# A change to a kernel

A Trainium2 kernel in Tile. Each change is traced through the code before it is run; then its result is given, and at the end why.

## The inputs

From the reference program:

~~~python
D_MODEL = 1024
BATCH = 1
SEQ = 256
DEPTH = 2
DEC_BATCH = 8
DEC_SEQ = 1
PAST_LEN = 2048
PAGE_SIZE = 128
N_EVEN = (DEPTH + 1) // 2
N_ODD = DEPTH // 2
GLA_HEADS = 4
GLA_DV = D_MODEL // 8
GLA_DK = GLA_DV // 2
GLA_RANK = 16
GLA_TAU = 16.0
GLA_CHUNK = 64
GLA_QK = GLA_HEADS * GLA_DK
GLA_V = GLA_HEADS * GLA_DV
SG_HEADS = 4
SG_CHUNK = 128
SG_WIDTH = D_MODEL // 2
SG_DH = SG_WIDTH // SG_HEADS
CONV_WIDTH = D_MODEL // 2
CONV_K = 31
CONV_BUF = CONV_K - 1
POOL_WIDTH = D_MODEL // 2
POOL_WINDOWS = (2, 4, 8, 16)
POOL_GROUPS = 4
POOL_DG = POOL_WIDTH // POOL_GROUPS
POOL_BUF = 15
D_FF = 2816
EPS = 1e-6
EVEN_IN = 2 * GLA_QK + 2 * GLA_V + GLA_RANK + 2 * SG_WIDTH
EVEN_MIX = GLA_V + SG_WIDTH
EVEN_SPLITS = (GLA_QK, 2 * GLA_QK, 2 * GLA_QK + GLA_V, 2 * GLA_QK + 2 * GLA_V,
               2 * GLA_QK + 2 * GLA_V + GLA_RANK, 2 * GLA_QK + 2 * GLA_V + GLA_RANK + SG_WIDTH)
ODD_IN = 2 * CONV_WIDTH + POOL_WIDTH
ODD_MIX = CONV_WIDTH + POOL_WIDTH
~~~

The reference program's inputs, by name, type and shape:

~~~text
x_prompt: float32 [1, 256, 1024]
x_sample: float32 [8, 1, 1024]
state_gla: float32 [1, 8, 4, 64, 128]
state_conv: float32 [1, 8, 30, 512]
state_pool: float32 [1, 8, 15, 512]
norm_g: float32 [2, 3, 1024]
ff_in: float32 [2, 2, 1024, 5632]
ff_out: float32 [2, 2, 2816, 1024]
ev_w_in: float32 [1, 1024, 2576]
ev_w_gate: float32 [1, 16, 256]
ev_b_gate: float32 [1, 256]
ev_gla_g: float32 [1, 4, 128]
ev_sg_ln_g: float32 [1, 512]
ev_sg_ln_b: float32 [1, 512]
ev_sg_w: float32 [1, 4, 128, 128]
ev_sg_b: float32 [1, 4, 128]
ev_w_out: float32 [1, 1024, 1024]
od_w_in: float32 [1, 1024, 1536]
od_conv_w: float32 [1, 31, 512]
od_conv_b: float32 [1, 512]
od_ln_g: float32 [1, 512]
od_ln_b: float32 [1, 512]
od_pool_w: float32 [1, 4, 128, 128]
od_pool_scale: float32 [1, 512]
od_w_out: float32 [1, 1024, 1024]
norm_f: float32 [1024]
~~~

## The kernel

This version passes the check below. Parts that the changes do not touch are left out, as marked.

~~~python
from contextlib import ExitStack
import numpy as np
import concourse.bacc as bacc
import concourse.bass as bass
import concourse.tile as tile
from concourse import mybir
from concourse._compat import with_exitstack
from concourse.bass_utils import run_bass_kernel_spmd
F32 = mybir.dt.float32
F32R = mybir.dt.float32r
I32 = mybir.dt.int32
AF = mybir.ActivationFunctionType
ALU = mybir.AluOpType
AX = mybir.AxisListType
PSUM = bass.MemoryType.PSUM
DRAM = bass.MemoryType.DRAM
P = 128
D = 1024
KT = D // P
SEQ = 256
NB = 8
T = SEQ + NB
# ... lines 23 to 42 left out
    return [(cols[c][0], k, cols[c][1], cols[c][2]) for c, k in col_steps(len(cols), KT, lead)]
def even_in_cols():
    w = ("ev_in",)
    cols = [(w, 1536, 16)]
    cols += [(w, 256 + P * i, P) for i in range(2)]
    cols += [(w, P * i, P) for i in range(2)]
    cols += [(w, 512 + P * i, P) for i in range(4)]
    cols += [(w, 2064 + P * i, P) for i in range(4)]
# ... lines 51 to 57 stand in the diff
    cols = pools[:POOL_FIRST]
    for i in range(4):
        cols += [(w, P * i, P), (w, 512 + P * i, P)]
    return cols + pools[POOL_FIRST:]
OUT_GROUPS = {"ev_out": ((0, 1, 2, 3, 4, 5), (6,), (7,)), "od_out": ((0, 1, 2, 4, 5, 3), (6,), (7,))}
OUT_KS = {"ev_out": ((4, 5, 6, 7), (0, 1, 2, 3)), "od_out": ((7, 6, 5, 4), (0, 1, 2, 3))}
FIRST_BLOCK, OUT_BLOCK = {"ev_out": 1, "od_out": 6}, 3
def blocks(g, n):
# ... lines 66 to 80 left out
            order += col_order(even_in_cols())
            order += out_order(("ev_out",))
        else:
            order += col_order(odd_in_cols())
            order += out_order(("od_out",))
        order += col_order(ff_in_cols(l, 1)) + ff_out_order(l, 1)
    return order
ORDER = weight_order()
# ... lines 89 to 96 stand in the diff
V_NF = 48
V_GLA = 56
V_CB = 60
V_LG = 64
V_LB = 68
V_PS = 72
V_CW = 76
V_W00 = V_CW + 4 * 31
NV = V_W00 + 4
# ... lines 106 to 110 left out
def host_consts():
    c = np.zeros((P, NC_), np.float32)
    c[:, C_ID:C_ID + P] = np.eye(P)
    s = np.arange(P)[:, None]
    t = np.arange(64)[None, :]
    s64 = s % 64
    for li, h in enumerate(LEVELS[:6]):
        same = (s64 // (2 * h)) == (t // (2 * h))
# ... lines 119 to 121 left out
    tt = np.arange(P)[None, :]
    c[:, C_TRI:C_TRI + P] = s <= tt
    for i in range(4):
        win = 2 << i
        c[:, C_CORR + 16 * i:C_CORR + 16 * (i + 1)] = win / np.minimum(np.arange(16) + 1, win)
    m = np.zeros((P, NM), np.float32)
    m[:, 0:P] = s <= tt
    for li, h in enumerate(LEVELS):
        mid = (tt // (2 * h)) * 2 * h + h
        up = (tt // h) % 2 == 1
        e = np.where(up, (s >= mid) & (s <= tt), (s > tt) & (s < mid))
# ... lines 133 to 137 left out
def trunk(ctx, tc, a, o):
    nc = tc.nc
    uses = {}
    class Buffers:
        def __init__(self, pool, bufs):
            self.pool, self.bufs, self.names = pool, bufs, {}
        def tile(self, shape, dtype, tag=None, name=None, bufs=None):
            if tag is None:
                return self.pool.tile(shape, dtype, name=name)
            n = bufs or self.bufs
            t = self.pool.tile(shape, dtype, tag=tag, name=name, bufs=n)
            names = self.names.setdefault(tag, [])
            if len(names) >= n:
                old = uses.pop(names[-n], None)
                if old:
                    uses[t.tensor.name] = [(0, P, 0, 1 << 20, max(u[4] for u in old), "free", True)]
            names.append(t.tensor.name)
            return t
    def pool(on, name, bufs=1, **kw):
        return Buffers(on.enter_context(tc.tile_pool(name=name, bufs=bufs, **kw)), bufs)
# ... lines 158 to 164 left out
    psm = pool(ctx, "psm", 4, space=PSUM)
    ps1 = pool(ctx, "ps1", 2, space=PSUM)
    ps2 = pool(ctx, "ps2", 1, space=PSUM)
# ... lines 168 to 174 left out
    vec = cst.tile([P, NV], F32, name="vec")
    nc.sync.dma_start(vec, a["vecs"])
    xall = act.tile([P, KT, T], F32, name="x")
    x = [xall[:, k, :] for k in range(KT)]
    con = cst.tile([P, NC_], F32, name="con")
    ident = con[:, C_ID:C_ID + P]
    class Clock:
        now = 0.0
        credit = 0.0
    SEM = 130.0
# ... lines 185 to 191 stand in the diff
    cur = {"slots": False, "chain": False, "rate": 300.0, "table": AF.Silu}
    DELAY = {("dve", "dve"): 127.0, ("act", "act"): 143.0, ("dve", "act"): 128.0, ("act", "dve"): 142.0,
             ("dve", "pe"): 250.0, ("act", "pe"): 260.0, ("pe", "dve"): 196.0, ("pe", "act"): 196.0,
             ("pe", "pe"): 0.0}
    TABLES = (AF.Silu, AF.Sigmoid, AF.Exp, AF.Ln, AF.Gelu_apprx_tanh)
    def width(ap):
        n = 1
# ... lines 199 to 206 left out
    def arrive(ap, at):
        name, p0, p1, lo, hi = span(ap)
        uses.setdefault(name, []).append((p0, p1, lo, hi, at, "dma", True))
# ... lines 210 to 225 left out
    def pe_run(ins, out, lhsT, rhs, cost):
        tc.keep_in_program_order(ins)
        t = Clock.now
        Clock.now = run_at("pe", t, out, (lhsT, rhs), cost)
        return Clock.now - t
    def product(out, lhsT, rhs, start, stop):
        n = width(rhs)
        if rhs.dtype == F32R:
            cost = n / 2.4 + 3.0
        else:
            cost = max(n * 4 / 2.4, 214.0) if lhsT.ap[0][1] > 64 else max(n * 4 / 2.4, 110.0)
            if lhsT.ap[0][1] == 64 and n == 64:
                cost = 40.0
        return pe_run(nc.tensor.matmul(out, lhsT=lhsT, rhs=rhs, start=start, stop=stop), out, lhsT, rhs, cost)
    def matmul(out, lhsT, rhs, start=True, stop=True):
        Clock.credit -= product(out, lhsT, rhs, start, stop)
# ... lines 242 to 247 stand in the diff
        def __init__(self, eng, key):
            self.eng, self.key = eng, key
        def __getattr__(self, name):
            f = getattr(self.eng, name)
            def call(*args, **kw):
                ins = tc.keep_in_program_order(f(*args, **kw))
                aps = [v for v in list(args) + list(kw.values()) if hasattr(v, "shape")]
# ... lines 255 to 257 left out
                if self.key == "act":
# ... lines 259 to 263 left out
                elif self.key == "pool":
# ... lines 265 to 272 left out
                E[self.key] = run_at(self.key, E[self.key], out, aps, t)
                return ins
            return call
    V, A, G = Engine(nc.vector, "dve"), Engine(nc.scalar, "act"), Engine(nc.gpsimd, "pool")
    def produce(name, at=None):
        avail[name] = Clock.now if at is None else at
    def need(*names):
        for n in names:
            while n not in avail or avail[n] > Clock.now:
                yield 50.0
# ... lines 283 to 285 left out
    def do(eng, *fs, after=0.0):
        while E[eng] > Clock.now + SLACK[eng] or after > Clock.now + 200.0:
            yield 50.0
        for f in fs:
            f()
        return E[eng] + SEM
    def until(t):
        while t > Clock.now - 50.0:
            yield 50.0
    def acquire(lock, n=1):
        while sum(t <= Clock.now for t in locks[lock]) < n:
            yield 50.0
        locks[lock].sort()
        del locks[lock][:n]
    def release(lock, at=0.0):
        if lock is not None:
            locks[lock].append(at)
    def idle():
        t = Clock.now
        Clock.credit = cur["rate"]
# ... lines 306 to 310 left out
    def take(lock):
        n = 0
        while not locks[lock]:
# ... lines 314 to 316 left out
        locks[lock].remove(min(locks[lock]))
    def slot():
        while Clock.credit <= 0.0:
            cur["slots"] = True
            yield 0.001
    def spawn(*gs):
        for g in gs:
            gens.append([g, 0.0])
# ... lines 325 to 345 left out
    def tick():
        Clock.credit = min(Clock.credit + cur["rate"], cur["rate"])
# ... lines 348 to 360 left out
    def load_chunk(issue=True):
# ... lines 362 to 365 left out
        if issue:
            tc.keep_in_program_order(nc.sync.dma_start(r[:, :n * P], a["wts"][c, :, :n * P]))
            raw_at[c] = max([Clock.now] + [u[4] for u in uses.get(r.tensor.name, ())]) + 4200.0
            arrive(r, raw_at[c])
    def split_hi(q=0, parts=1):
# ... lines 371 to 374 left out
        sl = slice(q * w, (q + 1) * w)
        A.activation(his[h][:, sl], raw[h][:, sl], AF.Copy)
# ... lines 377 to 379 left out
    def split_lo(q=0, parts=1):
# ... lines 381 to 384 left out
        sl = slice(q * w, (q + 1) * w)
# ... lines 386 to 390 left out
    def start():
# ... lines 392 to 394 left out
        at = 3650.0
        for what, i, q in (("x", 0, 2), ("w", 0, 0), ("w", 0, 1), ("x", 2, 4), ("w", 1, 0), ("x", 4, 6), ("w", 1, 1),
                           ("w", 2, 0), ("x", 6, 8), ("w", 2, 1), ("w", 3, 0), ("w", 3, 1)):
            if what == "x":
                nc.sync.dma_start(xall[:, i:q], a["xt"][:, i:q])
                arrive(xall[:, i:q], at)
            else:
                sl = slice(q * n, (q + 1) * n)
                nc.sync.dma_start(raw[i][:, sl], a["wts"][i, :, sl])
                raw_at[i] = at
                arrive(raw[i][:, sl], at)
            at += 740.0
        nc.sync.dma_start(con, a["consts"])
        arrive(con, at + 400.0)
        sqs = [tmp.tile([P, T], F32, tag="acc", name="start_acc", bufs=1)] + [tmp.tile([P, T], F32, tag=("sq", "rt", "gg", "sa")[k // 2], name=f"start_sq{k}")
                              for k in range(1, KT)]
        for what, k in (("x", 0), ("w", 0), ("x", 1), ("w", 1), ("x", 2), ("s", 1), ("w", 0), ("x", 3), ("x", 4),
                        ("w", 1), ("x", 5), ("w", 0), ("x", 6), ("s", 3), ("w", 1), ("x", 7), ("s", 5), ("s", 7)):
            if what == "x":
                g = vec[:, V_NG + k:V_NG + k + 1]
                xh[k] = part(act, f"start_xh{k}", f"xh{k}")
                xl[k] = part(act, f"start_xl{k}", f"xl{k}")
                A.activation(xh[k], x[k], AF.Copy, scale=g)
# ... lines 418 to 420 left out
            elif what == "s":
                A.activation(sqs[k], x[k], AF.Square)
# ... lines 423 to 431 left out
        cur["acc"] = [sqs[0], sqs[1]]
# ... lines 433 to 453 left out
    def wmm(ps, key, src, want, start, stop):
        if want not in avail:
            finish(want)
        xh, xl = src()
        hi, lo = next_tile(key)
# ... lines 459 to 462 left out
    def mm_psum(name):
        return psm.tile([P, 512], F32, tag="mm", name=name)
    def s1_psum(name):
        return ps1.tile([P, 512], F32, tag="s1", name=name)
# ... lines 467 to 483 left out
        V.scalar_tensor_tensor(out=t, in0=t, scalar=-10.0 / 3.0, in1=t, op0=ALU.add, op1=ALU.mult)
        V.scalar_tensor_tensor(out=y, in0=t, scalar=5.0, in1=y, op0=ALU.add, op1=ALU.mult)
        V.tensor_mul(t, y, y)
        V.scalar_tensor_tensor(out=t, in0=t, scalar=-0.0263671875, in1=v, op0=ALU.mult, op1=ALU.mult)
        V.scalar_tensor_tensor(out=y, in0=t, scalar=0.5625, in1=y, op0=ALU.add, op1=ALU.mult)
    def tok_blocks():
        return ((0, 0, P), (1, P, P), (2, 2 * P, NB))
    def bcast_cols(dst, r, col0, stride):
        for b, t0, n in tok_blocks():
            c = col0 + b * stride
            matmul(dst[:, t0:t0 + n], r[0:n, c:c + 1].to_broadcast([n, P]), ident[0:n, 0:n])
    def tok_sums(ps, src, col0, stride):
        srcs = src if isinstance(src, list) else [src]
# ... lines 497 to 507 left out
    def feed(k, gcol, name):
        h = part(act, f"{name}_xh{k}", f"xh{k}")
        l = part(act, f"{name}_xl{k}", f"xl{k}")
        g = vec[:, gcol + k:gcol + k + 1]
        t = yield from do("act", lambda: A.activation(h, x[k], AF.Copy, scale=g))
# ... lines 513 to 516 left out
    def squares(k, name):
        if k == 0:
            cur["acc"] = tmp.tile([P, T], F32, tag="acc", name=f"{name}_acc", bufs=1)
            yield from do("act", lambda: A.activation(cur["acc"], x[k], AF.Square))
        else:
            yield from acquire("sq")
            sq = tmp.tile([P, T], F32, tag="sq", name=f"{name}_sq{k}")
            t = yield from do("act", lambda: A.activation(sq, x[k], AF.Square))
# ... lines 525 to 528 left out
            t = yield from do("dve", lambda: V.tensor_add(cur["acc"], cur["acc"], sq), after=t)
# ... lines 530 to 532 left out
    def norm(name, src):
        yield from need(f"{src}_acc{KT - 1}")
        yield from acquire("s1")
        ps = s1_psum(f"{name}_ss")
        tok_sums(ps, cur["acc"], 0, 1)
        got = {}
        t = yield from do("dve", lambda: got.update(v=mean_eps(ps, 1, D, f"{name}_v")), after=Clock.now)
        release("s1", t)
        t = yield from do("dve", lambda: got.update(r=rsqrt(got["v"], 3, name)))
        yield from until(t)
        yield from acquire("s1")
        pb = s1_psum(f"{name}_pb")
        bcast_cols(pb, got["r"], 0, 1)
        rb = cur["rb"] = tmp.tile([P, T], F32, tag="rb", name=f"{name}_rb", bufs=1)
# ... lines 547 to 550 left out
    def columns(cols, evac, tag, src, lead=0):
        ps = {}
        waiting = []
        spawn_first(norm(tag, src))
        for ci, k in col_steps(len(cols), KT, lead):
            if k == 0:
                if lead and ci in (4, 5):
                    if ci == 4:
                        take("s2")
                        both = ps2.tile([P, 1024], F32, tag="s2", name=f"{tag}_c45")
# ... lines 561 to 575 left out
    def resid(m, ps, rb, gcol, name, lock="mm"):
# ... lines 577 to 595 left out
    def split_act(src, hi, lo, scale=None, after=0.0):
# ... lines 597 to 604 left out
    def swiglu(l, i, src, next_g, after=None):
        name = f"ff{l}{i}"
        with ExitStack() as on:
            gp = pool(on, f"g{l}{i}")
            if G_PAD[l, i]:
                gp.tile([P, G_PAD[l, i]], F32, name=f"{name}_pad")
# ... lines 611 to 647 left out
    def mixer_out(w, yh, yl, next_g, name):
        ps = {}
        first, second = OUT_KS[w]
        for g in OUT_GROUPS[w]:
            for ms in blocks(g, FIRST_BLOCK[w]):
                for k in first:
                    for m in ms:
                        if k == first[0] and m in (4, 5):
                            if m == 4:
                                take("s2")
                                both = ps2.tile([P, 1024], F32, tag="s2", name=f"{name}_o45")
# ... lines 659 to 672 left out
    def even_mixer(src, next_g):
        with ExitStack() as on:
# ... lines 675 to 701 left out
            w0 = ev.tile([P, 4, NB], F32, name="w0")
# ... lines 703 to 721 left out
            def gate():
# ... lines 723 to 731 left out
                both = evb.tile([P, 1024], F32, tag="big", name="gate_e")
# ... lines 733 to 779 left out
                ps = ps2.tile([P, 1024], F32, tag="s2", name=f"ex{p}{b}")
# ... lines 781 to 785 left out
                e = evb.tile([P, 8, P], F32, tag="big", name=f"e{p}{b}")
# ... lines 787 to 790 left out
                xk = evb.tile([P, 8, P], F32, tag="big", name=f"xk{p}{b}")
                xq = evb.tile([P, 8, P], F32, tag="big", name=f"xq{p}{b}")
# ... lines 793 to 801 left out
            def scores(p, b):
                yield from need(f"xk{p}{b}")
                yield from acquire("s2")
                ps = ps2.tile([P, 2, 512], F32, tag="s2", name=f"sc{p}{b}")
# ... lines 806 to 809 left out
                for lev in range(7):
                    for h2, r in halves:
                        for c in range(2):
                            cs = slice(c * 64, c * 64 + 64)
# ... lines 814 to 837 left out
            def cross(p):
                yield from need(f"xk{p}0", f"xk{p}1")
                yield from acquire("s1", 2)
                yield from slot()
                both = [s1_psum(f"cr{p}{h2}") for h2 in range(2)]
                for h2, ps in enumerate(both):
                    r = slice(h2 * 64, h2 * 64 + 64)
                    matmul(ps[:, :P], XK[p, 0][r, 7, :], XQ[p, 1][r, 0, :])
                for h2, ps in enumerate(both):
                    pb = PB[2 * p + h2] = ev.tile([P, P], F32, tag=f"pb{p}{h2}", name=f"pb{p}{h2}")
                    t = yield from do("act", lambda: A.copy(pb, ps[:, :P]), after=Clock.now)
                    release("s1", t)
                produce(f"pb{p}", t)
                yield from need(f"sc{p}0", f"sc{p}1")
                for _ in range(4):
                    release("big")
            ksE = ev.tile([P, 2, 256], F32, name="ksE")
            def suffixes():
                yield from need("la", "ktok")
                yield from acquire("s1")
                yield from slot()
                ps = s1_psum("ks")
                for b in range(2):
# ... lines 861 to 864 left out
                    for lt, bb in terms:
                        for src in (la_h, la_l):
                            matmul(ps[:, b * 256:(b + 1) * 256], lt, src[:, bb * 256:(bb + 1) * 256],
                                   n == 0, n == 2 * len(terms) - 1)
                            n += 1
                t = yield from do("act", lambda: A.activation(ksE.rearrange("p b d -> p (b d)"), ps, AF.Exp,
                                                              scale=1.0 / 16), after=Clock.now)
                release("s1", t)
# ... lines 873 to 875 left out
            def final_state():
                yield from need("ksE", "vtok0", "vtok1")
                yield from acquire("s1")
                yield from slot()
                ps = s1_psum("fs")
                for h in range(4):
                    r = slice((h % 2) * 64, (h % 2) * 64 + 64)
                    cs = slice((h // 2) * P, (h // 2 + 1) * P)
                    for b in range(2):
                        matmul(ps[r, cs], ksE[:, b, h * 64:(h + 1) * 64], vtok[b][:, h * P:(h + 1) * P], b == 0, b == 1)
                fs = ev.tile([P, 256], F32, name="fs_sb")
                t = yield from do("act", lambda: A.copy(fs, ps[:, :256]), after=Clock.now)
                release("s1", t)
                nc.gpsimd.dma_start(o["gla_p"], fs)
            def sample_load(p):
                yield from need("vtok2", "xk11")
                yield from acquire("big")
                S[p] = evb.tile([P, NB, P], F32, tag="big", name=f"S{p}")
                nc.gpsimd.dma_start(S[p], a["sgla"][:, p])
                arrive(S[p], Clock.now + 5000.0)
                produce(f"S{p}", Clock.now + 5000.0)
            def sample_state(p):
                yield from need(f"S{p}", "os")
                yield from acquire("big")
                vb = evb.tile([P, NB, P], F32, tag="big", name=f"vb{p}")
                src = vbd.rearrange("b (p h d) -> p h b d", p=2, h=2)
                for h2 in range(2):
                    nc.gpsimd.dma_start(vb[h2 * 64:(h2 + 1) * 64], src[p, h2].partition_broadcast(64))
                arrive(vb, Clock.now + 6000.0)
                yield 6000.0
                t = [0.0] * NB
                for b0 in (0, 4):
                    for b in range(b0, b0 + 4):
                        t[b] = yield from do("act", lambda: A.activation(S[p][:, b], S[p][:, b], AF.Copy,
                                                                         scale=sa[:, p * NB + b:p * NB + b + 1]))
                for b in range(NB):
                    yield from do("dve", lambda: V.scalar_tensor_tensor(
                        out=S[p][:, b], in0=vb[:, b], scalar=kT[p][:, SEQ + b:SEQ + b + 1], in1=S[p][:, b],
                        op0=ALU.mult, op1=ALU.add), after=t[b])
                release("big")
                release("big", E["dve"] + 4000.0)
                nc.gpsimd.dma_start(o["gla_s"][:, p], S[p])
            def sample_q():
                yield from need("sa", "q0", "q1", "k0", "k1")
                halves = [(p, h2, slice(h2 * 64, h2 * 64 + 64)) for p in range(2) for h2 in range(2)]
                yield from do("dve", *[lambda p=p, h2=h2, r=r: V.tensor_mul(
                    qbd[r, p, :, h2], qT[p][r, SEQ:T], sa[r, p * NB:(p + 1) * NB]) for p, h2, r in halves])
                t = yield from do("dve", *[lambda p=p, h2=h2, r=r: V.tensor_mul(
                    qk[r, p, h2, :], qT[p][r, SEQ:T], kT[p][r, SEQ:T]) for p, h2, r in halves])
# ... lines 925 to 929 left out
            def readout(p):
                yield from need(f"pt{p}0", f"pt{p}1", f"pb{p}", "vtok0", "vtok1", "vln0", "vln1", "vln2")
                oT = out_tile()
                yield from acquire("s1")
                yield from slot()
                ps = s1_psum(f"o{p}")
                for h2 in range(2):
                    h = 2 * p + h2
                    hs = slice(h * P, (h + 1) * P)
# ... lines 939 to 942 left out
                    yield from slot()
                t = yield from do("act", lambda: A.copy(oT[:, 2 * p:2 * p + 2, 0:SEQ],
                                                        ps.rearrange("p (h t) -> p h t", h=2)), after=Clock.now)
                release("s1", t)
                produce(f"o{p}", t)
            def readout_sample():
                yield from need("S0", "S1", "qs", "vln0", "vln1", "vln2", "v3")
                oT = out_tile()
                yield from acquire("s1")
                ps = s1_psum("os")
                yield from slot()
                matmul(ps[:, 32:64], mat[:, 9 * P:10 * P].bitcast(F32), qk.rearrange("p a h b -> p (a h b)"))
                for p in range(2):
                    for b in range(NB):
                        yield from slot()
                        c = (p * NB + b) * 2
                        matmul(ps[:, c:c + 2], S[p][:, b, :], qbd[:, p, b, :])
                t = yield from do("dve", *[lambda h=h: V.tensor_mul(
                    oT[:, h, SEQ:T], vT[h][:, SEQ:T], ps[:, 32 + h * NB:32 + (h + 1) * NB]) for h in range(4)],
                    *[lambda p=p: V.tensor_add(
                        oT[:, 2 * p:2 * p + 2, SEQ:T], oT[:, 2 * p:2 * p + 2, SEQ:T],
                        ps[:, p * 16:(p + 1) * 16].rearrange("p (b h) -> p h b", h=2)) for p in range(2)],
                    after=Clock.now)
                release("s1", t)
                produce("os", t)
            def onorm():
                yield from need("os")
                sq = []
                for h in range(4):
                    yield from need(f"o{h // 2}")
# ... lines 973 to 975 left out
                    t = yield from do("act", lambda: A.activation(sq[h], osum["o"][:, h], AF.Square))
                yield from until(t)
                yield from acquire("s1")
                yield from slot()
                ps = s1_psum("osum")
                for h in range(4):
                    quarter(ps[32 * h:32 * h + 32, :T], mat[:, 9 * P:9 * P + 32].bitcast(F32), sq[h], True, True, h)
# ... lines 983 to 987 left out
                release("s1", t)
# ... lines 989 to 993 left out
            def oscale(h):
                yield from need("or", f"r{h}")
                oT = osum["o"]
                t = yield from do("dve", lambda: V.scalar_tensor_tensor(
                    out=oT[:, h], in0=oT[:, h], scalar=vec[:, V_GLA + h:V_GLA + h + 1], in1=rT[h],
                    op0=ALU.mult, op1=ALU.mult))
                produce(f"og{h}", t)
            def out_parts(name, i0, *after):
                yield from need(*after)
                yield from acquire("big", 2)
                hi = evb.tile([P, 4, T], F32R, tag="big", name=f"{name}h")
                lo = evb.tile([P, 4, T], F32R, tag="big", name=f"{name}l")
# ... lines 1006 to 1008 left out
            def oout(p):
                yield from need(f"og{2 * p}", f"og{2 * p + 1}", "oa")
                yield from acquire("s1", 2)
                yield from slot()
                pbs = []
                for h in (2 * p, 2 * p + 1):
                    q = slice(32 * h, 32 * h + 32)
                    pbs.append((h, s1_psum(f"ob{h}")))
                    matmul(pbs[-1][1][:, :T], ident[q, 32 * h:32 * h + 1].to_broadcast([32, P]), osum["r"][q])
# ... lines 1018 to 1020 left out
                for h, pb in pbs:
# ... lines 1022 to 1024 left out
                    release("s1", t)
                    spawn(osplit(h, m, t))
# ... lines 1027 to 1030 left out
            def lnorm():
# ... lines 1032 to 1041 left out
                for b, _, n in tok_blocks():
                    yield from need(f"vln{b}")
# ... lines 1044 to 1057 left out
            def mixed(h):
                yield from need("ln", f"u{h}", "ob")
                hs = slice(h * P, (h + 1) * P)
                yield from acquire("s1")
                yield from slot()
                ps = s1_psum(f"mx{h}")
                for b in range(2):
                    matmul(ps[:, b * P:(b + 1) * P], vln[b][:, hs], wst[:, h, :])
                matmul(ps[:, SEQ:T], vln[2][:, hs], w0[:, h, :])
                yield from acquire("oo")
                m = ev2.tile([P, T], F32, tag="oo", name=f"mxt{h}")
                t = yield from do("dve", lambda: V.tensor_add(
                    m[:, 0:SEQ].rearrange("p (b t) -> p b t", b=2), ps[:, 0:SEQ].rearrange("p (b t) -> p b t", b=2),
                    sgb[:, h, :].unsqueeze(1).to_broadcast([P, 2, P])),
                    lambda: V.tensor_scalar(m[:, SEQ:T], ps[:, SEQ:T], sgb[:, h, 0:1], None, op0=ALU.add),
                    lambda: V.tensor_mul(m, m, uT[h]), after=Clock.now)
                release("s1", t)
# ... lines 1075 to 1077 left out
            def to_dram():
                yield from need("vtok2")
                nc.gpsimd.dma_start(vbd, vtok[2])
                produce("vbd")
            def scaled(dst, src):
                t = yield from do("dve", lambda: V.tensor_mul(dst, src, cur["rb"]))
                release("mm")
                return t
            def evac(ci, ps):
                rb = cur["rb"]
                src = ps[:, :T]
                if ci == 0:
                    t = yield from do("dve", lambda: V.tensor_mul(zT[0:16, :], ps[0:16, :T], rb[0:16]))
                    release("mm")
                    produce("z", t)
                elif ci < 3:
                    t = yield from scaled(kT[ci - 1], src)
                    produce(f"k{ci - 1}", t)
                elif ci < 5:
                    p = ci - 3
                    t = yield from do("dve", lambda: V.scalar_tensor_tensor(
                        out=qT[p], in0=src, scalar=64 ** -0.5, in1=rb, op0=ALU.mult, op1=ALU.mult))
                    release("mm")
                    produce(f"q{p}", t)
                elif ci < 9:
                    h = ci - 5
                    vT[h] = ev.tile([P, T], F32, tag=f"vg{h}", name=f"vT{h}")
                    t = yield from scaled(vT[h], src)
                    produce(f"v{h}", t)
                elif ci < 13:
                    h = ci - 9
                    t = yield from scaled(gv[:, h], src)
                    yield from need("ex11", "exks")
                    t = yield from do("act", lambda: A.activation(gv[:, h], gv[:, h], AF.Gelu_apprx_tanh), after=t)
                    produce(f"g{h}", t)
                elif ci < 17:
                    h = ci - 13
                    t = yield from scaled(uT[h], src)
                    yield from need("ex11", "exks")
                    t = yield from do("act", lambda: A.activation(uT[h], uT[h], AF.Gelu_apprx_tanh), after=t)
                    produce(f"u{h}", t)
                else:
                    h = ci - 17
                    t = yield from scaled(rT[h], src)
                    t = yield from do("act", lambda: A.activation(rT[h], rT[h], AF.Silu), after=t)
# ... lines 1123 to 1125 left out
            spawn(gate())
            for p in range(2):
                spawn(exponents(p, 0), exponents(p, 1), scores(p, 0), scores(p, 1), cross(p))
            spawn(k_tok(), suffixes())
            spawn(*[tok_layout(vtok[b], vT, b, vs, f"vtok{b}") for b in (2, 0, 1)], to_dram())
            spawn(sample_q(), sample_load(0), sample_load(1))
            spawn(*[tok_layout(vln[b][0:tok_blocks()[b][2]], [gv[:, i] for i in range(4)], b, gs, f"vln{b}") for b in range(3)])
            spawn(lnorm(), readout_sample(), readout(0), readout(1), onorm(), final_state())
            spawn(out_parts("ob", 4, "S0", "S1"), out_parts("oa", 0, "or"), *[mixed(h) for h in range(4)])
            for p in range(2):
                spawn(oscale(2 * p), oscale(2 * p + 1), oout(p))
            spawn(sample_state(0), sample_state(1))
# ... lines 1138 to 1148 stand in the diff
            xs = od.tile([P, 4, NB, 16], F32, name="xs")
            nc.gpsimd.dma_start(xs, a["spool"])
            pw = od.tile([P, 4, P], F32, name="pw")
            nc.gpsimd.dma_start(pw, a["poolw"])
            for i in range(4):
                nc.gpsimd.memset(gp[i][:, 0:30], 0.0)
                nc.gpsimd.memset(gp[i][:, 30 + SEQ:], 0.0)
                nc.gpsimd.memset(xp[i][:, 0:15], 0.0)
            cv = [od.tile([P, T], F32, name=f"cv{i}") for i in range(4)]
            oneN = od.tile([P, P], F32, name="oneN")
            nc.gpsimd.memset(oneN, 1.0 / 512)
            yh, yl = [None] * 8, [None] * 8
# ... lines 1161 to 1184 stand in the diff
                        out, src = late.pop(0)
                        tc.keep_in_program_order(nc.gpsimd.dma_start(out, src))
                        n += 1
# ... lines 1188 to 1205 stand in the diff
                pr = od2.tile([P, NB, 31], F32, tag="pr", name=f"pr{i}")
                V.tensor_mul(pr, gs[:, i], vec[:, w0:w0 + 31].unsqueeze(1).to_broadcast([P, NB, 31]))
                V.tensor_reduce(out=cv[i][:, SEQ:T], in_=pr, op=ALU.add, axis=AX.X)
                V.tensor_scalar(cv[i][:, SEQ:T], cv[i][:, SEQ:T], vec[:, V_CB + i:V_CB + i + 1], None, op0=ALU.add)
            def pooled(i, rb, ps):
                win = 2 << i
                yield from do("dve", lambda: V.tensor_mul(xp[i][:, 15:15 + SEQ], ps[:, 0:SEQ], rb[:, 0:SEQ]),
                              lambda: V.tensor_mul(xs[:, i, :, 15], ps[:, SEQ:T], rb[:, SEQ:T]))
                late.append((o["pool_p"][:, i], xp[i][:, SEQ:SEQ + 15]))
                if i == 0:
                    late.append((o["pool_s"], xs))
                release("mm")
                yield from acquire("pool")
                yield from acquire("pd")
                pd = pds[i] = od2.tile([P, T], F32, tag="pd", name=f"pd{i}")
                s, n = xp[i], 1
                while n < win:
                    w = od.tile([P, 15 + SEQ], F32, tag=f"pw{n % 3}", name=f"pw{i}_{n}")
                    yield from do("dve", lambda: V.tensor_add(w[:, 2 * n - 1:], s[:, 2 * n - 1:],
                                                              s[:, n - 1:15 + SEQ - n]))
                    s, n = w, 2 * n
                ss = sml.tile([P, NB], F32, tag="pss", name=f"pss{i}")
                t = yield from do(
                    "dve",
                    lambda: V.tensor_mul(s[:, 15:31], s[:, 15:31], con[:, C_CORR + 16 * i:C_CORR + 16 * (i + 1)]),
                    lambda: V.scalar_tensor_tensor(out=pd[:, 0:SEQ], in0=s[:, 15:15 + SEQ], scalar=1.0 / win,
                                                   in1=xp[i][:, 15:15 + SEQ], op0=ALU.mult, op1=ALU.subtract),
                    lambda: V.tensor_reduce(out=ss, in_=xs[:, i, :, 16 - win:16], op=ALU.add, axis=AX.X),
                    lambda: V.scalar_tensor_tensor(out=pd[:, SEQ:T], in0=ss, scalar=1.0 / win, in1=xs[:, i, :, 15],
# ... lines 1235 to 1237 left out
            def pool_mm(i):
                yield from need(f"pd{i}")
                yield from acquire("s1")
                yield from slot()
                pp = s1_psum(f"pp{i}")
                matmul(pp[:, :T], pw[:, i, :], pds[i])
                release("pd")
                t = yield from split_act(pp[:, :T], yh[4 + i], yl[4 + i], scale=vec[:, V_PS + i:V_PS + i + 1],
                                         after=Clock.now)
                release("s1", t)
                produce(f"od_y{4 + i}", t)
            def evac(ci, ps):
                rb = cur["rb"]
                ci -= POOL_FIRST
                if 0 <= ci < 8:
                    i = ci // 2
                    if ci % 2 == 0:
                        yield from acquire("ta")
                        keep[i] = tmp.tile([P, T], F32, tag="ta", name=f"ga{i}")
                        t = yield from do("dve", lambda: V.tensor_mul(keep[i], ps[:, :T], rb))
                        release("mm")
                        produce(f"ga{i}", t)
                    else:
                        yield from need(f"ga{i}")
                        yield from acquire("sa")
                        yield from acquire("gg")
                        g = tmp.tile([P, T], F32, tag="sa", name=f"gt{i}")
                        t = yield from do("dve", lambda: V.tensor_mul(g, ps[:, :T], rb))
# ... lines 1266 to 1273 stand in the diff
                                          after=t)
                        release("ta")
                        release("gg")
                        produce(f"glu{i}", t)
                        yield from until(t)
                        late.append((o["conv_p"][:, i], gp[i][:, SEQ:SEQ + 30]))
                        yield from do("dve", lambda: conv_sample(i))
                        if i == 3:
                            late.append((o["conv_s"], gs))
                else:
                    yield from pooled(3 - POOL_FIRST - ci if ci < 0 else 11 - POOL_FIRST - ci, rb, ps)
            def mean():
                yield from need("cd0", "cd1", "cd2")
                yield from acquire("rt")
                some = tmp.tile([P, T], F32, tag="rt", name="cvsum")
                t = yield from do("dve", lambda: V.tensor_add(some, cv[0], cv[1]),
                                  lambda: V.tensor_add(some, some, cv[2]))
                yield from until(t)
                yield from need("cd3")
                yield from acquire("s1")
                mu = s1_psum("mu")
                matmul(mu[:, :T], oneN, some, True, False)
                matmul(mu[:, :T], oneN, cv[3], False, True)
                release("rt")
                t = yield from do("dve", *[lambda i=i: V.tensor_sub(cv[i], cv[i], mu[:, :T]) for i in range(4)],
                                  after=Clock.now)
                release("s1", t)
                yield from acquire("sq", 2)
                yield from acquire("rt", 2)
                sq = [tmp.tile([P, T], F32, tag=("sq", "rt")[i // 2], name=f"csq{i}") for i in range(4)]
                t = yield from do("act", *[lambda i=i: A.activation(sq[i], cv[i], AF.Square) for i in range(4)])
                t = yield from do("dve", lambda: V.tensor_add(sq[0], sq[0], sq[1]),
                                  lambda: V.tensor_add(sq[2], sq[2], sq[3]),
                                  lambda: V.tensor_add(sq[0], sq[0], sq[2]))
                yield from until(t)
                yield from acquire("s1")
                vs = s1_psum("cvar")
                tok_sums(vs, sq[0], 0, 1)
                for lock in ("sq", "sq", "rt", "rt"):
                    release(lock)
                got = {}
                t = yield from do("dve", lambda: got.update(v=mean_eps(vs, 1, 512, "cvv")), after=Clock.now)
                release("s1", t)
                t = yield from do("dve", lambda: got.update(r=rsqrt(got["v"], 3, "cv")))
                yield from until(t)
                yield from acquire("s1")
                pb = s1_psum("cvb")
                bcast_cols(pb, got["r"], 0, 1)
                for i in range(4):
                    yield from acquire("ta")
                    c = tmp.tile([P, T], F32, tag="ta", name=f"cn{i}")
                    t = yield from do("dve", lambda: V.tensor_mul(c, cv[i], pb[:, :T]), after=Clock.now)
                    spawn(silu(i, c, t))
                release("s1", t)
            def silu(i, c, t):
                yield from acquire("gg")
                s = tmp.tile([P, T], F32, tag="gg", name=f"cs{i}")
                t = yield from do("act", lambda: A.activation(s, c, AF.Silu, scale=vec[:, V_LG + i:V_LG + i + 1],
                                                              bias=vec[:, V_LB + i:V_LB + i + 1]), after=t)
                release("ta")
# ... lines 1334 to 1340 stand in the diff
    for i in range(WARM):
        wp = s1_psum(f"warm{i}")
        matmul(wp[:, :256], warm[:, :P], warm)
    start()
    swiglu(0, 0, "start", V_NG + 8)
# ... lines 1346 to 1369 stand in the diff
        def scaled(m):
            yield from need(f"ff11n_x{m}")
            yield from do("act", lambda: A.activation(yt[:, m], x[m], AF.Copy, scale=vec[:, V_NF + m:V_NF + m + 1]))
            produce(f"yt{m}")
        got = {}
        def first_sums():
            yield from need(f"ff11n_acc{KT - 2}")
            yield from acquire("s1")
            yield from slot()
            ps = s1_psum("fin_s6")
            tok_sums(ps, cur["acc"], 0, 1)
            t = yield from do("dve", lambda: got.update(v=mean_eps(ps, 1, D, "fin_v")), after=Clock.now)
            release("s1", t)
        spawn(first_sums())
        swiglu(1, 1, "odn", None, after=scaled)
        v6 = got["v"]
        ps = s1_psum("fin_ss")
# ... lines 1387 to 1390 left out
        V.scalar_tensor_tensor(out=v6[:, 0:2], in0=ps[:, 0:2], scalar=1.0 / D, in1=v6[:, 0:2], op0=ALU.mult, op1=ALU.add)
        V.scalar_tensor_tensor(out=v6[0:NB, 2:3], in0=ps[0:NB, 2:3], scalar=1.0 / D, in1=v6[0:NB, 2:3],
                               op0=ALU.mult, op1=ALU.add)
# ... lines 1394 to 1396 left out
        pb = s1_psum("fin_pb")
        bcast_cols(pb, r, 0, 1)
        finish(*[f"yt{m}" for m in range(KT)])
        for m, n, q in ((0, 1, nc.sync), (1, 1, nc.scalar), (2, 2, nc.sync), (4, 2, nc.scalar), (6, 2, nc.sync)):
            V.tensor_mul(yt[:, m:m + n], yt[:, m:m + n], pb[:, :T].unsqueeze(1).to_broadcast([P, n, T]))
            q.dma_start(o["y"][:, m:m + n], yt[:, m:m + n])
def pack_inputs(inp):
    f = {k: np.asarray(v) for k, v in inp.items()}
# ... lines 1405 to 1410 left out
    wts = np.zeros((NCHUNK, P, CT, P), np.float32)
    for n, (w, k, c0, nc_) in enumerate(ORDER):
        wts[n // CT, :, n % CT, :nc_] = mats[w][k * P:(k + 1) * P, c0:c0 + nc_]
    def cols(v):
        return v.reshape(-1, P).T
    vec = np.zeros((P, NV), np.float32)
    vec[:, V_NG:V_NG + 48] = cols(f["norm_g"])
    vec[:, V_NF:V_NF + 8] = cols(f["norm_f"])
    vec[:, V_GLA:V_GLA + 4] = cols(f["ev_gla_g"])
    vec[:, V_CB:V_CB + 4] = cols(f["od_conv_b"])
    vec[:, V_LG:V_LG + 4] = cols(f["od_ln_g"])
    vec[:, V_LB:V_LB + 4] = cols(f["od_ln_b"])
    vec[:, V_PS:V_PS + 4] = cols(f["od_pool_scale"])
    vec[:, V_CW:V_CW + 124] = f["od_conv_w"][0].reshape(31, 4, P).transpose(2, 1, 0).reshape(P, 124)
    vec[:, V_W00:V_W00 + 4] = f["ev_sg_w"][0, :, 0, 0][None, :]
    xt = np.concatenate([f["x_prompt"][0], f["x_sample"][:, 0]], axis=0)
# ... lines 1427 to 1436 stand in the diff
        "wts": wts.reshape(NCHUNK, P, CT * P),
        "vecs": vec,
        "xt": xt.T.reshape(KT, P, T).transpose(1, 0, 2),
        "consts": consts,
        "mats": m,
        "wgate": np.concatenate([f["ev_w_gate"][0], f["ev_b_gate"]], axis=0),
        "sgla": f["state_gla"][0].reshape(NB, 2, 2, 64, P).transpose(2, 3, 1, 0, 4).reshape(P, 2, NB, P),
        "lnrows": np.concatenate([f["ev_sg_ln_g"], f["ev_sg_ln_b"]], axis=0),
        "sgb": f["ev_sg_b"][0],
# ... lines 1446 to 1452 stand in the diff
OUTS = {
    "y": (P, KT, T),
    "gla_p": (P, 256),
    "gla_s": (P, 2, NB, P),
    "sgv_p": (P, 512),
    "sgv_s": (NB, 512),
    "conv_p": (P, 4, 30),
# ... lines 1460 to 1463 left out
def unpack(r):
    y = r["y"].transpose(2, 1, 0).reshape(T, D)
    gp = r["gla_p"].reshape(2, 64, 2, P).transpose(2, 0, 1, 3).reshape(4, 64, P)
    gs = r["gla_s"].reshape(2, 64, 2, NB, P).transpose(3, 2, 0, 1, 4).reshape(NB, 4, 64, P)
    out = (
        y[:SEQ][None],
        y[SEQ:T][:, None],
        gp[None, None],
# ... lines 1472 to 1474 left out
        r["conv_p"].transpose(2, 1, 0).reshape(30, 512)[None, None],
        r["conv_s"][..., 1:].transpose(2, 3, 1, 0).reshape(NB, 30, 512)[None],
        r["pool_p"].transpose(2, 1, 0).reshape(15, 512)[None, None],
        r["pool_s"][..., 1:].transpose(2, 3, 1, 0).reshape(NB, 15, 512)[None],
    )
    return tuple(np.ascontiguousarray(v) for v in out)
# ... lines 1481 to 1489 left out
~~~

## The check

Each version is built for the chip and then run in the instruction-level simulator with its race detector on. The run must end, and the outputs must be finite and agree with the reference within bounds. A version can fail by a data race, a semaphore race, a deadlock, NaN or inf, wrong values, a read of memory that it has not written, or a refusal by the build. The simulator fills memory that was never written with NaN and refuses most reads of bytes that still belong to an earlier tile. Tile gives a tile its slot at its first write; tiles of one tag take their slots in the order in which the code first writes them, while other ready work may be reordered; a deadlock over slots is found when the kernel is built.

## Change 1, to the kernel above

~~~diff
--- before.py
+++ after.py
@@ -51,7 +51,7 @@
     cols += [(w, 1552 + P * i, P) for i in range(4)]
     cols += [(w, 1024 + P * i, P) for i in range(4)]
     return cols
-POOL_FIRST = 2
+POOL_FIRST = 1
 def odd_in_cols():
     w = ("od_in",)
     pools = [(w, 1024 + P * i, P) for i in (3, 2, 1, 0)]
@@ -89,8 +89,7 @@
 NTILE = len(ORDER)
 NHALF = NTILE // HT
 NCHUNK = (NTILE + CT - 1) // CT
-TAPS, QUADS = 31, 8
-WIN = 4 * (QUADS - 1) + SEQ
+TAPS = 31
 G_PAD = {(0, 0): 48, (0, 1): 16, (1, 0): 16, (1, 1): 48}
 WARM = 5
 V_NG = 0
@@ -185,7 +184,7 @@
     SLACK = {"dve": 400.0, "act": 400.0}
     E = {"dve": 0.0, "act": 0.0, "pool": 0.0}
     gens, avail = [], {}
-    locks = {"s1": [0.0] * 2, "s2": [0.0], "mm": [0.0] * 4, "rr": [0.0] * 4, "pool": [0.0], "big": [0.0] * 6,
+    locks = {"s1": [0.0] * 2, "s2": [0.0], "mm": [0.0] * 4, "rr": [0.0] * 2, "pool": [0.0], "big": [0.0] * 6,
              "msk": [0.0], "pr": [0.0] * 2}
     for t in ("ta", "sa", "gg", "rt", "sq", "oo", "osq", "pds", "pd"):
         locks[t] = [0.0] * 2
@@ -242,6 +241,8 @@
     def quarter(out, lhsT, rhs, start, stop, j):
         cost = 27.0 if j else SEQ * 4 / 2.4 + 3.0
         Clock.credit -= pe_run(nc.tensor.matmul(out, lhsT=lhsT, rhs=rhs, start=start, stop=stop), out, lhsT, rhs, cost)
+    def sixteenth(out, lhsT, rhs, start, stop):
+        Clock.credit -= pe_run(nc.tensor.matmul(out, lhsT=lhsT, rhs=rhs, start=start, stop=stop), out, lhsT, rhs, 29.0)
     def transpose(out, src):
         Clock.credit -= pe_run(nc.tensor.transpose(out, src, ident), out, src, ident, 107.0)
     class Engine:
@@ -1138,11 +1139,10 @@
             columns(even_in_cols(), evac, "evin", src)
             finish(*[f"ev_y{i}" for i in OUT_KS["ev_out"][0]])
             mixer_out("ev_out", yh, yl, next_g, "ev")
-    def odd_mixer(src, next_g, dg):
+    def odd_mixer(src, next_g, dg, eye):
         with ExitStack() as on:
-            od, od2, odd = pool(on, "od"), pool(on, "od2", 2), pool(on, "odd", space=DRAM)
+            od, od2 = pool(on, "od"), pool(on, "od2", 2)
             gp = [od.tile([P, 32 + SEQ], F32, name=f"gp{i}") for i in range(4)]
-            gd = [odd.tile([P, 32 + SEQ], F32, name=f"gd{i}") for i in range(4)]
             gs = od.tile([P, 4, NB, 31], F32, name="gs")
             nc.gpsimd.dma_start(gs, a["sconv"])
             xp = [od.tile([P, 15 + SEQ], F32, name=f"xp{i}") for i in range(4)]
@@ -1161,24 +1161,9 @@
             od.tile([P, 16], F32, name="od_pad")
             for i in range(8):
                 yh[i], yl[i] = part(od, f"oyh{i}"), part(od, f"oyl{i}")
-            keep, shifted, pds = {}, {}, {}
-            TO_DRAM, SHIFT = 3500.0, 10600.0
+            keep, pds = {}, {}
             late = []
-            def shifts(i):
-                yield from need(f"glu{i}")
-                tc.keep_in_program_order(nc.gpsimd.dma_start(gd[i], gp[i]))
-                t = Clock.now
-                yield from acquire("rr")
-                yield from until(t + TO_DRAM)
-                rr = shifted[i] = od2.tile([P, 4, WIN], F32, tag="rr", name=f"rr{i}", bufs=4)
-                for s in range(4):
-                    tc.keep_in_program_order(nc.gpsimd.dma_start(
-                        rr[32 * s:32 * s + 32], gd[i].rearrange("(j c) t -> c j t", c=32)[:, :, s:s + WIN]))
-                arrive(rr, t + SHIFT)
-                produce(f"shift{i}", t + SHIFT)
-                produce(f"asked{i}")
             def outputs():
-                yield from need("asked3")
                 n = 0
                 while n < 10:
                     if late:
@@ -1188,18 +1173,32 @@
                     else:
                         yield 50.0
             def conv(i):
-                yield from need(f"shift{i}", "glu_in")
+                yield from need(f"glu{i}")
                 yield from acquire("s2")
-                ps = ps2.tile([P, 1024], F32, tag="s2", name=f"conv{i}")
-                for q in range(QUADS):
-                    for j in range(4):
-                        quarter(ps[32 * j:32 * j + 32, 0:SEQ], dg[i][:, q, j], shifted[i][:, j, 4 * q:4 * q + SEQ],
-                                q == 0, q == QUADS - 1, j)
+                yield from slot()
+                ps = ps2.tile([P, 4, SEQ], F32, tag="s2", name=f"conv{i}")
+                pairs = [(j, (j + s) % 4) for s in range(4) for j in range(4)]
+                for q in range(0, TAPS, 4):
+                    for j, n in pairs if q else sorted(pairs, key=lambda v: v[0] % 2):
+                        if q + n < TAPS:
+                            r = slice(32 * j, 32 * j + 32)
+                            sixteenth(ps[32 * n:32 * n + 32, j, :], dg[i][r, q + n], gp[i][r, q + n:q + n + SEQ],
+                                      q == 0 and j % 2 == 0, q + n + 4 >= TAPS)
+                yield from acquire("rr")
+                rr = od2.tile([P, 4, SEQ], F32, tag="rr", name=f"rr{i}")
+                t = yield from do("act", lambda: A.copy(rr, ps), after=Clock.now)
+                release("s2", t)
+                yield from until(t)
+                yield from acquire("s1")
+                yield from slot()
+                cs = s1_psum(f"cs{i}")
+                for j in range(4):
+                    quarter(cs[32 * j:32 * j + 32, 0:SEQ], eye, rr[:, j], True, True, j)
                 release("rr")
                 acc = cv[i][:, 0:SEQ]
-                t = yield from do("act", lambda: A.activation(acc, ps[:, 0:SEQ], AF.Identity,
+                t = yield from do("act", lambda: A.activation(acc, cs[:, 0:SEQ], AF.Identity,
                                                               bias=vec[:, V_CB + i:V_CB + i + 1]), after=Clock.now)
-                release("s2", t)
+                release("s1", t)
                 produce(f"cd{i}", t)
             def conv_sample(i):
                 w0 = V_CW + 31 * i
@@ -1266,8 +1265,6 @@
                         release("mm")
                         s = tmp.tile([P, T], F32, tag="gg", name=f"sg{i}")
                         t = yield from do("act", lambda: A.activation(s, g, AF.Sigmoid), after=t)
-                        if i == 3:
-                            produce("glu_in")
                         release("sa")
                         t = yield from do("dve", lambda: V.tensor_mul(gp[i][:, 30:30 + SEQ], keep[i][:, :SEQ], s[:, :SEQ]),
                                           lambda: V.tensor_mul(gs[:, i, :, 30], keep[i][:, SEQ:T], s[:, SEQ:T]),
@@ -1334,7 +1331,7 @@
                 t = yield from split_act(s, yh[i], yl[i], after=t)
                 release("gg")
                 produce(f"od_y{i}", t)
-            spawn(*[shifts(i) for i in range(4)], outputs(), mean(), *[pool_mm(i) for i in (3, 2, 1, 0)],
+            spawn(outputs(), mean(), *[pool_mm(i) for i in (3, 2, 1, 0)],
                   *[conv(i) for i in range(4)])
             columns(odd_in_cols(), evac, "odin", src)
             mixer_out("od_out", yh, yl, next_g, "od")
@@ -1346,24 +1343,24 @@
     even_mixer("ff00n", V_NG + 16)
     with ExitStack() as on:
         dgp = pool(on, "dg")
-        cw = dgp.tile([P, 4 * QUADS * 4 + 32], F32, name="cw")
-        nc.gpsimd.dma_start(cw, a["convw"])
-        n = QUADS * 4
-        dg = [dgp.tile([P, QUADS, 4, 32], F32, name=f"dg{i}") for i in range(4)]
+        eye = dgp.tile([P, 32], F32, name="eye")
+        nc.gpsimd.dma_start(eye, a["eye"])
+        dg = [dgp.tile([P, TAPS, 32], F32, name=f"dg{i}") for i in range(4)]
         def side():
             yield 5000.0
-            eye = cw[:, 4 * n:].unsqueeze(1).to_broadcast([P, 16, 32])
             for i in range(4):
-                for q in range(0, QUADS, 4):
+                for q, n in ((0, 16), (16, TAPS - 16)):
                     yield 3500.0
-                    w = cw[:, i * n + 4 * q:i * n + 4 * q + 16].unsqueeze(2).to_broadcast([P, 16, 32])
-                    yield from do("dve", lambda: V.tensor_mul(dg[i][:, q:q + 4].rearrange("p q j c -> p (q j) c"), eye, w))
+                    w0 = V_CW + TAPS * i + q
+                    w = vec[:, w0:w0 + n].unsqueeze(2).to_broadcast([P, n, 32])
+                    yield from do("dve", lambda: V.tensor_mul(dg[i][:, q:q + n],
+                                                              eye.unsqueeze(1).to_broadcast([P, n, 32]), w))
             produce("diag")
         spawn(side())
         swiglu(0, 1, "evn", V_NG + 24)
         swiglu(1, 0, "ff01n", V_NG + 32)
         finish("diag")
-        odd_mixer("ff10n", V_NG + 40, dg)
+        odd_mixer("ff10n", V_NG + 40, dg, eye)
     with ExitStack() as on:
         fin = pool(on, "fin")
         yt = fin.tile([P, KT, T], F32, name="yt")
@@ -1427,10 +1424,6 @@
     consts, m = host_consts()
     sconv = np.zeros((P, 4, NB, 31), np.float32)
     sconv[..., :30] = f["state_conv"][0].reshape(NB, 30, 4, P).transpose(3, 2, 0, 1)
-    taps = np.zeros((4 * QUADS, 4, 4, 32), np.float32)
-    taps[:TAPS] = f["od_conv_w"][0].reshape(TAPS, 4, 4, 32)
-    taps = taps.reshape(QUADS, 4, 4, 4, 32).transpose(1, 4, 2, 0, 3).reshape(P, 4 * QUADS * 4)
-    convw = np.concatenate([taps, np.tile(np.eye(32, dtype=np.float32), (4, 1))], axis=1)
     spool = np.zeros((P, 4, NB, 16), np.float32)
     spool[..., :15] = f["state_pool"][0].reshape(NB, 15, 4, P).transpose(3, 2, 0, 1)
     arrays = {
@@ -1446,7 +1439,7 @@
         "sgwt": f["ev_sg_w"][0].transpose(2, 0, 1),
         "sconv": sconv,
         "spool": spool,
-        "convw": convw,
+        "eye": np.tile(np.eye(32, dtype=np.float32), (4, 1)),
         "poolw": f["od_pool_w"][0].transpose(1, 0, 2),
     }
     return {k: np.ascontiguousarray(v) for k, v in arrays.items()}
~~~

### Trace

1. The hunks, in order.
- `POOL_FIRST = 1`: column order of `odd_in_cols` and the index arithmetic in the odd `evac`.
- `QUADS` and `WIN` go, `TAPS = 31` stays.
- Lock `"rr"` drops from 4 tokens to 2.
- New `sixteenth`: a plain matmul with a clock cost.
- `odd_mixer` takes `eye`; DRAM pool `odd` and `gd` go.
- `shifts`, `shifted` and the wait on `"asked3"` in `outputs` go.
- `conv`: PSUM tile `[P, 4, SEQ]` of tag `s2`, 32×32 matmuls, copy to `rr` (tag `rr`, pool `od2`), four matmuls with `eye` into an `s1` tile.
- `produce("glu_in")` goes; `shifts` leaves the `spawn`.
- `eye` is loaded by DMA; `dg[i]` becomes `[P, 31, 32]`, built from `vec`.
- Host: `convw` is replaced by `eye`.

2. `POOL_FIRST = 1`. `pools` is ordered 3, 2, 1, 0, so the columns are pool 3, eight conv columns, pools 2, 1, 0. In `evac`, `ci -= POOL_FIRST`. Column 0 gives ci = -1 and `3 - POOL_FIRST - ci` = 3. Columns 9, 10, 11 give ci = 8, 9, 10 and `11 - POOL_FIRST - ci` = 2, 1, 0. The indices match. `ORDER` uses the same function on host and device.

3. `dg` and `eye`. `vec[:, V_CW + 31*i + tap]` at partition p holds the weight of channel 128i + p. The two trips cover taps 0..15 and 16..30; the last column read is 76 + 93 + 16 + 14 = 199, below `V_W00` = 200. `eye[p, c]` is 1 where c = p mod 32, so `dg[i][p, tap, c]` is diagonal within each 32-row block and fully written. `finish("diag")` precedes `odd_mixer`. SBUF shrinks: `rr` goes from 4 × 4544 B to 2 × 4096 B per partition, and `cw` (640 B) becomes `eye` (128 B).

4. Geometry of `ps`. `[P, 4, SEQ]` fp32 is 4096 B per partition, two banks, the same as the other `s2` tiles. Index j sits at byte 1024j: j = 0, 1 share bank 0, and j = 2, 3 share bank 1. In `sixteenth(ps[32 * n:32 * n + 32, j, :], dg[i][r, q + n], gp[i][r, q + n:q + n + SEQ], ...)` with `r = slice(32 * j, 32 * j + 32)`, both operands start at partition 32j, so j is the row tile. The output starts at partition 32n, so n is the column tile and the quadrant. The largest read of `gp` is tap 30, columns 30..285 of 288, written by the memsets and the multiply before `produce(f"glu{i}", t)`.

5. Written-bits, first trip. The sort by `v[0] % 2` is stable, so q = 0 issues (0,0), (2,2), (0,1), (2,3), (0,2), (2,0), (0,3), (2,1), then (1,1), (3,3), (1,2), (3,0), (1,3), (3,1), (1,0), (3,2). `q == 0 and j % 2 == 0` sets start on the first eight, one for each bank × quadrant. The Trainium skill, "PSUM — Partial Sum Buffer", states that a first matmul clears the bits of the whole bank on the quadrants it writes, and that a later group on disjoint columns without the flag finds its bits clear and overwrites. The odd j use columns 256..511 of the bank, so stale data is not accumulated. No start follows at q = 4..28. At q = 28 the pairs with n = 3 are skipped by `q + n < TAPS`; their stop fell at q = 24, tap 27, as 27 + 4 ≥ 31. All 16 regions are written, 124 matmuls in all.

6. Values. Region (quadrant n, j) holds, for channels 32j..32j+31, the sum over taps ≡ n mod 4. `quarter(cs[32 * j:32 * j + 32, 0:SEQ], eye, rr[:, j], True, True, j)` contracts over 128 partitions with the stacked identity, which adds the four quadrants into channel 32j + c. The four matmuls share one full-height row tile and write different quadrants, each with its own start. The bias is then added as before. The arithmetic is right if the writes land in order.

7. Do two row tiles write one bank with nothing between them? In the removed code each `quarter` had K = 128, one row tile, four column tiles. Now `ps` is a single tile whose bank 0 receives row tiles 0 and 1, and bank 1 row tiles 2 and 3. At q = 4 `pairs` begins (0,0), (1,1), (2,2), (3,3), (0,1), (1,2). Matmuls 1 and 2 are adjacent, on row tiles 0 and 1, both into bank 0, at quadrants 0 and 1. The same PSUM page of the Trainium skill quotes the vendor: different column tiles may share a bank at one time, different row tiles may not, and software must synchronise them. It adds that two such writes into one bank × quadrant raised the collision error when measured.

8. The stricter case, same bank × quadrant. At q = 4, (1,1) is matmul 2 and (0,1) is matmul 5: both bank 0, quadrant 1, row tiles 1 and 0, three instructions apart. At q = 0, (0,1) is matmul 3 and (1,1) is matmul 9, again bank 0, quadrant 1. The Trainium skill, "TensorE: Matmul & The Clock Gate", states that matmuls start and end in program order, but that tiles on different row groups run concurrently with starts about 4 ns apart. Each matmul streams 256 fp32 columns, and the kernel's own cost of 29 ns each counts on the overlap. Program order therefore does not keep them apart. `pe_run` only calls `tc.keep_in_program_order(ins)`, and Tile gives two TensorE writes queue order alone. The two regions are disjoint columns of one tile. The passing code avoids this case: `cross` takes `both = [s1_psum(...) for h2 in range(2)]`, one tile per row half, and `oout` takes one tile per head for its 32-row operands. No printed line orders the new writes.

9. Slots and locks. `conv` holds `s2`, takes `rr`, releases `s2`, takes `s1`, releases `rr` after the four matmuls are issued. Two tokens match the two buffers of `od2`. `rr` is first written by `A.copy(rr, ps)` over all 128 partitions and 1024 columns. `mean` waits for `cd3` before it acquires `s1`, and `pool_mm` waits for `pd{i}` before it does, so neither holds `s1` while waiting on `conv`. `conv(0)` may now start while `columns` still runs. `columns` takes `s2` only under `lead`, and this call passes none. The body of `take` is left out.

10. Removed waits. `"asked3"` only delayed output DMAs; `outputs` still counts 10 (four `pool_p`, `pool_s`, four `conv_p`, `conv_s`). Each entry is appended after its producer is emitted: `conv_s` after `conv_sample(3)`, which follows the last write to `gs`. `pool_s` is appended at `i == 0`, the last pool column under step 2, after every `xs[:, i, :, 15]` write. `"glu_in"` has no remaining reader in the printed lines.

11. Weighing. Indices, values, space and locks close. An open fault is steps 7 and 8: TensorE writes from row tiles 0 and 1, and from 2 and 3, into a shared bank and quadrant with only queue order between them, present from the odd half of q = 0 in `conv(0)` on every schedule. The forecast is a PSUM bank conflict, reported as a data race. A refusal at build for the same cause ranks second, since no printed line shows such a check.

Verdict before the run: it fails with a data race (chance of passing: 30 in 100).

### Result

The version failed with a data race.

~~~text
PsumBankConflict: PSUM bank conflict (core 0): PE WRITE(conv0_9277) and the earlier PE WRITE(conv0_9277) both use PSUM bank 6, partitions 32-63, and nothing orders them: the earlier instruction is PE instruction #5857 and engine PE is only synchronized with PE instructions through #5842. PSUM collision: two Tensor Engine matmuls from different row tiles (stationary operands at SBUF partitions 0 and 32, tiling mode 32x32) write the same PSUM bank quadrant (partitions 32-63 and 32-63) without ordering. The PE array runs different row tiles of one tiling mode concurrently; on trn2 this is NRT error 1004 (PSUM_COLLISION) at 4 or more fp32 columns per matmul and silently wrong sums at 1-2 columns.
Prior Instruction I-9280 :  PE Matmult out=[dt.float32@conv0_9277_set+32768:[[1024, 32], [1, 256]]] in=[dt.float32@gp0_8979_set+1:[[288, 32], [1, 256]], dt.float32@dg0_4206_set+32:[[992, 32], [1, 32]]] start_tensor_calc=True stop_tensor_calc=False tile_size=(32, 32) tile_position=(0, 32) 
Current Instruction I-9286 :  PE Matmult out=[dt.float32@conv0_9277_set+33024:[[1024, 32], [1, 256]]] in=[dt.float32@gp0_8979_set+9217:[[288, 32], [1, 256]], dt.float32@dg0_4206_set+31776:[[992, 32], [1, 32]]] start_tensor_calc=False stop_tensor_calc=False tile_size=(32, 32) tile_position=(32, 32) 
~~~

## Trying a fix

Steps 7 and 8 found this fault. Prior I-9280 is (j, n) = (0, 1), stationary at partition 0; current I-9286 is (1, 1), stationary at partition 32. Both write bank 6, partitions 32-63. A repair must give each row tile its own bank or a cross-engine wait; two passes do both.

~~~diff
--- before.py
+++ after.py
@@ -1176,16 +1176,19 @@
                 yield from need(f"glu{i}")
                 yield from acquire("s2")
-                yield from slot()
-                ps = ps2.tile([P, 4, SEQ], F32, tag="s2", name=f"conv{i}")
-                pairs = [(j, (j + s) % 4) for s in range(4) for j in range(4)]
-                for q in range(0, TAPS, 4):
-                    for j, n in pairs if q else sorted(pairs, key=lambda v: v[0] % 2):
-                        if q + n < TAPS:
-                            r = slice(32 * j, 32 * j + 32)
-                            sixteenth(ps[32 * n:32 * n + 32, j, :], dg[i][r, q + n], gp[i][r, q + n:q + n + SEQ],
-                                      q == 0 and j % 2 == 0, q + n + 4 >= TAPS)
                 yield from acquire("rr")
                 rr = od2.tile([P, 4, SEQ], F32, tag="rr", name=f"rr{i}")
-                t = yield from do("act", lambda: A.copy(rr, ps), after=Clock.now)
+                for j0 in (0, 2):
+                    yield from slot()
+                    ps = ps2.tile([P, 2, 512], F32, tag="s2", name=f"conv{i}{j0}")
+                    pairs = [(j, (j + s) % 4) for s in range(4) for j in (j0, j0 + 1)]
+                    for q in range(0, TAPS, 4):
+                        for j, n in pairs:
+                            if q + n < TAPS:
+                                r = slice(32 * j, 32 * j + 32)
+                                sixteenth(ps[32 * n:32 * n + 32, j - j0, 0:SEQ], dg[i][r, q + n],
+                                          gp[i][r, q + n:q + n + SEQ], q == 0, q + n + 4 >= TAPS)
+                    t = yield from do("act", lambda: A.copy(rr[:, j0:j0 + 2], ps[:, :, 0:SEQ]), after=Clock.now)
+                    if j0 == 0:
+                        yield from until(t)
                 release("s2", t)
                 yield from until(t)
@@ -1335,4 +1338,5 @@
                   *[conv(i) for i in range(4)])
             columns(odd_in_cols(), evac, "odin", src)
+            finish("cd3")
             mixer_out("od_out", yh, yl, next_g, "od")
     for i in range(WARM):
~~~

Each bank now takes one row tile per pass. The second tile of the single-buffer tag `s2` waits for the scalar copy, which waits for the first pass. Each bank and quadrant holds one group, started at q = 0; 124 matmuls remain. Holding `s2` longer could let `mixer_out` take it before `conv(3)`; `finish("cd3")` removes that deadlock. The left-out scheduler lines and a fault hidden behind the first one remain the main risks. Chance of passing: 80 in 100.

The patched version passed the check.

The run confirms that the two passes with `finish("cd3")` pass the check; the patched version was not run on a chip. The patch cures the fault and keeps the 32-row matmuls. It gives up the overlap of four row tiles, since two now run per pass, and holds `mixer_out` back until `cd3`. No run tried the two passes without `finish("cd3")`, so the forecast's deadlock, which rests on left-out lines, is unproven. The forecast's "must" is too strict: a single full-height row tile, as in the removed code, would also avoid the fault.

## Why change 1 failed

The deciding rule, in the message and in the Trainium skill, "PSUM — Partial Sum Buffer": matmuls from different row tiles of one tiling mode run concurrently and must not write one bank and quadrant without synchronisation. Queue order does not supply that. Before the change the `quarter` calls had K = 128, a single row tile, which protected these lines. A chip is exposed too: each matmul writes 256 columns, above the 4 at which error 1004 appears. The failing version was not run on a chip.

The trace in hindsight. Step 8 decided it, by naming the colliding pair at q = 0; steps 4, 5 and 7 supplied the bank layout, the issue order and the rule, and these hold. Step 9 rested on the left-out body of `take` and on the partly printed `columns`. The result settles the doubt of step 11: the build accepted the kernel and the race detector reported the conflict. The trace named no second fault, and the patched version showed none in the check.

To carry over. When a change puts matmuls on different row tiles, compute the bank and quadrant of each output from byte offsets. Two row tiles of one tiling mode that meet in one bank and quadrant need a wait, an explicit drain or another placement, since program order on TensorE does not separate them. Separate banks satisfy both the message's rule and the vendor's broader one quoted in step 7.
